# A change to a kernel

A Trainium2 kernel in raw Bass. Each change is traced through the code before it is run; then its result is given, and at the end why.

## The inputs

From the reference program:

~~~python
D_MODEL = 1024
BATCH = 1
SEQ = 512
DEPTH = 2
N_MIXERS = 2
PLE_DIM = 256
CONV_DIM = D_MODEL
CONV_WIDTH = 31
HEAD_DIM = 64
HEADS_PER_GROUP = 8
DILATION_GROUPS = ((128, 1), (512, 4), (2048, 16))
N_GROUPS = len(DILATION_GROUPS)
QKV_DIM = N_GROUPS * HEADS_PER_GROUP * HEAD_DIM
ATTN_OUT_DIM = HEADS_PER_GROUP * HEAD_DIM
BLOCK = 128
ROPE_THETA = 500000.0
ROT_DIM = HEAD_DIM // 4
EPS = 1e-6
NEG_INF = -1e30
N_CONV_LAYERS = (DEPTH + 1) // 2
N_ATTN_LAYERS = DEPTH // 2
OUT_SCALE = (2.0 * DEPTH) ** -0.5
PLE_SCALE = 0.5
DEPTH_2 = 1
CHUNK = 64
ATT_HEADS = 8
ATT_KV_HEADS = 2
ATT_HEAD_DIM = 64
IDX_HEADS = 8
IDX_HEAD_DIM = 64
TOPK_MAX = 256
Q_BLOCK = 128
MLSTM_HEADS = 4
MLSTM_QK_DIM = 64
MLSTM_V_DIM = 128
CONV_WIDTH_2 = 4
MIX_A = ATT_HEADS * ATT_HEAD_DIM
MIX_B = MLSTM_HEADS * MLSTM_V_DIM
D_FF = 2816
D_IN = sum(SPLIT_WIDTHS)
_drawn_inputs = setup_inputs
def setup_inputs(seed=0):
    out = dict(first_inputs(seed))
    for name, value in second_inputs(seed + 1).items():
        if name != "x":
            out[name + "_2"] = value
    return out
def setup_inputs(seed=0):
    import zlib
    import numpy as np
    out = dict(_drawn_inputs(seed))
    spreads = {}
    factors = {'norm_g': 7.191,
     'conv_dw_b': 5.406,
     'conv_ln_g': 8.0,
     'conv_ln_b': 8.0,
     'attn_q_norm': 8.0,
     'attn_k_norm': 8.0,
     'ple_norm_g': 33.731,
     'ffn1_norm_2': 5.276,
     'mix_norm_2': 3.849,
     'q_norm_2': 94.389,
     'k_norm_2': 92.637,
     'idx_k_norm_2': 112.232,
     'conv_b_2': 28.871,
     'b_i_2': 200.0,
     'b_f_2': 39.472,
     'm_head_norm_2': 64.0,
     'ffn2_norm_2': 23.702}
    for name, (base, spread) in spreads.items():
        noise = np.random.default_rng([zlib.crc32(name.encode()), seed]).standard_normal(out[name].shape)
        drawn = base * np.exp(spread * noise) if base else spread * noise
        out[name] = __import__('jax').numpy.asarray(drawn.astype(out[name].dtype))
    for name, factor in factors.items():
        out[name] = (out[name] * factor).astype(out[name].dtype)
    return out
~~~

## The kernel

This version passes the check below. Parts that the changes do not touch are left out, as marked.

~~~python
from collections import defaultdict
from contextlib import ExitStack, contextmanager
import numpy as np
import concourse.bass as bass
from concourse import mybir
P = 128
S = 512
D = 1024
KC = D // P
RING = 4
AHEAD = 3
EPS = 1e-6
# ... lines 13 to 43 left out
READS = (8, 8, 8, 8, 40, 4, 8, FF, 8, 28, 16, 4, 8, FF, 8)
TILES = (25, 4, 8, 8, 40, 4, 8, 2 * FF, 24, 28, 16, 4, 8, 2 * FF, 24)
TILES0 = [sum(TILES[:n]) for n in range(15)]
READ0 = [4 + sum(READS[:n]) for n in range(15)]
# ... lines 48 to 71 left out
    def up(self, sem, by=1):
# ... lines 73 to 76 left out
        before = dict(self.n)
# ... lines 78 to 90 left out
V_TILES = (7, 8, 9)
SUM_SLOT = {t + 1: n for n, t in enumerate(QK_TILES)}
V_SLOT = {t + 1: g for g, t in enumerate(V_TILES)}
# ... lines 94 to 115 left out
def build(nc, weights, x_in, ple_in, pos_in, params_in, consts_in, masks_in, out, spill):
    ctx = ExitStack()
    with ctx:
# ... lines 119 to 198 left out
        read_out = sem("read_out")
# ... lines 200 to 270 left out
        def begin(k, stage):
            k.n[tile_done], k.n[read_out] = TILES0[stage], READ0[stage]
# ... lines 273 to 276 left out
                if v and s not in (tile_done, read_out, "prep", "tile") and s not in landed + lo_landed:
# ... lines 278 to 357 left out
        def _(sp):
# ... lines 359 to 374 left out
            for m in range(KC):
                sp.wait_ge(read_out, READ0[LAST] + m + 1)
# ... lines 377 to 379 left out
        def _(pool):
# ... lines 381 to 412 left out
            for c in range(4):
                for j in range(SLOTS):
                    if j in QK_TILES:
# ... lines 416 to 418 left out
                        pool.wait_ge(read_out, READ0[4] + SLOTS * c + j + 1)
# ... lines 420 to 429 left out
        def _(act):
# ... lines 431 to 442 left out
                    act.wait_ge(tile_done, k.at("prep", 1 - RING))
# ... lines 444 to 448 left out
            def prep():
                prep_hi()
                prep_low()
            def prep_rates(tiles, **more):
                return {"prep": tiles, **{landed[s]: 4 * tiles for s in range(RING)}}
# ... lines 454 to 483 left out
            def new_x(m, n, hi, gain, made, order=None):
                act.wait_ge(made, k.up(made))
                if hi is not None:
                    for j in range(m, m + n):
                        dst, src = hi[:, j, :], X[:, j, :]
                        if order is not None:
                            dst, src = residues(dst), order(src)
                        act.activation(dst, src, ACT.Copy, scale=col(gain, j)).then_inc(split_hi, 1)
# ... lines 492 to 502 left out
            def ple(hi, gain, order=None):
# ... lines 504 to 506 left out
                for u in range(KC):
# ... lines 508 to 513 left out
                    new_x(u, 1, hi, gain, x_new, order)
            def adds_to_x(parts, hi, gain, squared=True, between=None, keep=False):
                for u in range(KC):
# ... lines 517 to 520 left out
                    if squared:
                        new_x(u, 1, hi, gain, read_out)
# ... lines 523 to 582 left out
                                   scale=col("taps", 32 * c + CONV_W - 1 - t)).then_inc(taps_begun, 1)
                copy(cv_yh[:, c % 2, PAD:PAD + S], cv_a[:, c % 2, :])
                act.activation(cv_yl[:, c % 2, PAD:PAD + S].bitcast(F32R), cv_a[:, c % 2, :], ACT.Copy, scale=-1.0)\
                    .then_inc(y_hi, 1)
                k.up(y_hi)
                prep()
                if c < KC - 1:
                    make_diag(c)
                prep()
                if c < KC - 1:
                    conv_gate(c + 1)
                    prep()
                if c in PLE_AT:
                    m = PLE_AT.index(c)
                    act.wait_ge(ple_loaded, 32)
                    copy(pl_hi[:, m, :], pl_raw[:, m, :])
                    act.activation(pl_lo[:, m, :].bitcast(F32R), pl_raw[:, m, :], ACT.Copy, scale=-1.0)\
                        .then_inc(ple_hi, 1)
                act.wait_ge(tile_done, CONV_DONE["g", c])
                act.activation(cv_G[:, c, :], ps[:, 4, :], ACT.Silu).then_inc(gate_out, 1)
                k.up(gate_out)
            prep()
            prep()
            k.up(y_done, KC)
            stage_end(act, "act", k, 0)
            begin(k, 1)
            def projected(t):
                act.wait_ge(tile_done, k.up(tile_done))
                for q in range(2):
                    at = 4 * (t % 2) + 2 * q
                    src = ps[:, 4 * (t == 2) + 2 * q:4 * (t == 2) + 2 * q + 2, :]
                    dst = pl_P0[:, at:at + 2, :] if t < 2 else (pl_half, pl_raw)[t - 2][:, 2 * q:2 * q + 2, :]
                    copy(dst, src).then_inc(read_out, 1)
                    k.up(read_out)
                if t >= 2:
                    act.wait_ge(read_out, k.at(read_out))
                    act.dma_start(spill[:, 4 * (t - 2):4 * (t - 2) + 4, :], (pl_half, pl_raw)[t - 2][:, :, :])\
                        .then_inc(spilled, 16)
            k.up(pe_out)
            logs()
            act.wait_ge(y_done, k.at(y_done))
            projected(0)
            for c in range(KC):
                act.wait_ge(n_done, k.up(n_done))
                square(cv_Y[:, c, :])
                if c == 3:
                    prep()
            guess(7, 1.0 / D, sq_used, KC)
            for c in range(KC + 1):
                if c < KC:
                    act.wait_ge(tmp_done, k.up(tmp_done))
                    act.activation(sq[:, c % 2, :], tmp[:, c % 2, :], ACT.Silu, bias=col("ln_b", c))\
                        .then_inc(act_out, 1)
                    k.up(act_out)
                if c:
                    split(H_hi[:, c - 1, :], src=cv_Y[:, c - 1, :])
                if c == 1:
                    projected(1)
# ... lines 641 to 647 stand in the diff
            begin(k, 2)
            def angles(u):
                if u == KC - 1:
                    act.wait_ge(angles_done, 2)
# ... lines 652 to 658 stand in the diff
            ple(H_hi, "norm_g1", by_residue)
            stage_end(act, "act", k, 3)
            begin(k, 4)
            act.wait_ge(spilled, 32)
            act.dma_start(at_mask[:, :, :], masks_in).then_inc(mask_loaded, 16)
            k.up(dve_out)
            normed = k.n[n_done]
            def exps(a, n):
                for u in pair_units(n):
                    act.wait_ge(m_done, UNITS * a + u + 1)
                    st, probs = at_st[:, u % 4, :], unit_home(a, u)
                    act.activation(probs, probs, ACT.Exp, bias=st[:, 1:2], accum_out=st[:, 2:3]).then_inc(e_done, 1)
            def turned_out(a, n):
                used = UNITS * a + 2 * n - 2 * (a == 3 and n > 0)
                if used:
                    act.wait_ge(o_done, used)
                for u in pair_units(n):
                    act.wait_ge(t_done, UNITS * a + u + 1)
                    turned = ps[:, turned_bank(u), :]
                    bands = turned[:, 0:2 * (P + HALF_BAND)].rearrange("p (h x) -> p h x", h=2)[:, :, 0:P]
                    home = turned_home(a, u)
                    copy(home[:, 0:NQ * HEAD].rearrange("p (b h q) -> p h b q", h=2, q=QB),
                         bands.rearrange("p h (b q) -> p h b q", q=QB))
                    copy(home[:, NQ * HEAD:PT_COLUMNS], turned[:, WINDOW:S]).then_inc(pt_done, 1)
            def values_out(pair, v):
                act.wait_ge(v_turned, GROUPS * pair + v + 1)
                copy(at_V[:, 3 * (pair % 2) + v, :], ps[:, 1, :]).then_inc(v_copied, 1)
            for c in range(4):
                a = c - 1
                for j in range(SLOTS):
                    if c == 0 and j == 0:
                        prep()
                        logs()
                        guess(4, 1.0 / D)
                    if j - 1 in SUM_SLOT:
                        k.up(sq_used)
                        guess_var()
                    if j == 9:
                        values_out(c, 0)
                        exps(c, 0)
                    if a >= 0:
                        if j < 2:
                            values_out(a, 1 + j)
                        if j in (0, 2, 4, 6):
                            turned_out(a, j // 2)
                        if j in (1, 3, 5):
                            exps(a, (j + 1) // 2)
                        if j == 8:
                            split(at_Yh[:, a, :], 0)
                    if c or j:
                        prep()
                    k.up(tile_done)
                    k.up(read_out)
                    if j == GATE_TILE:
                        act.wait_ge(read_out, k.at(read_out))
                        act.activation(at_SG[:, c % 2, :], at_SG[:, c % 2, :], ACT.Silu).then_inc(gated, 1)
                        k.up(gated)
                        logs()
                    elif j in V_TILES:
                        pass
                    else:
                        if j == 0 and c:
                            act.wait_ge(read_out, k.at(read_out, -1))
                        act.wait_ge(tile_done, k.at(tile_done))
                        raw = at_raw[:, 6 * (c % 2) + QK_TILES.index(j), :]
                        copy(raw, ps[:, slot_bank(j), :]).then_inc(read_out, 1)
                        act.wait_ge(read_out, k.at(read_out))
                        square(raw)
            values_out(3, 1)
            turned_out(3, 0)
            exps(3, 1)
            values_out(3, 2)
# ... lines 731 to 736 stand in the diff
            attention_over(k, unit=(m_done, e_done, t_done, pt_done, o_done), chunk=(n_done,))
            stage_end(act, "act", k, 4)
            begin(k, 5)
# ... lines 740 to 746 stand in the diff
            stage_end(act, "act", k, 6)
            begin(k, 7)
            ffn_up()
            stage_end(act, "act", k, 7)
            begin(k, 8)
            act.wait_ge(restored, 16)
            adds_to_x(3, H_hi, "mix", keep=True)
            stage_end(act, "act", k, 8)
            begin(k, 9)
            prep()
            logs()
            guess(4, 1.0 / D)
            prep()
            for c in range(KC):
                split(N_hi[:, c, :], c % 2)
                if c == 3:
                    prep()
            prep()
            k.up(tile_done, RAW_TILES)
            k.up(read_out, RAW_TILES)
            def exps(u):
                n = P * (SPARSE_UNITS[u][2] + 1)
                act.wait_ge(m_done, k.up(m_done))
                act.activation(ds_P[:, u % 2, 0:n], ds_P[:, u % 2, 0:n], ACT.Exp, bias=ds_st[:, u, 1:2],
                               accum_out=ds_st[:, u, 2:3]).then_inc(e_done, 1)
                k.up(e_done)
            for t in range(13):
                if t == 2:
                    act.wait_ge(small_turned, 1)
                    act.activation(IW[:, :, 0:8], ps[:, 4, :].rearrange("p (b r) -> p b r", r=P)[:, :, 0:8],
                                   ACT.Copy, scale=(HEAD ** -0.5) * (8 ** -0.5)).then_inc(small_copied, 1)
                if t == 2:
                    act.wait_ge(conv_done, t - 1)
                    act.activation(ml_U[:, t - 2, :], ml_h[:, :], ACT.Silu).then_inc(xc_done, 1)
                if t == 6:
                    act.wait_ge(gates_in, 1)
                    logs()
                    link(act.activation(ml_m[0:MH, :], ml_g[:, 1, :], ACT.Abs))
                    link(act.activation(ml_m[0:MH, :], ml_m[0:MH, :], ACT.Exp, scale=-1.0))
                    act.activation(ml_m[0:MH, :], ml_m[0:MH, :], ACT.Ln, bias=1.0).then_inc(logs_done, 1)
                if t == IDX_TILE + 2:
                    guess(4, 1.0 / HEAD, sq_used)
                if t == 10:
                    act.wait_ge(small_turned, 2)
                    copy(ml_cT[:, :, 0:4], ps[:, 4, 0:16].rearrange("p (b h) -> p b h", h=4)).then_inc(small_copied, 1)
                if t == 12:
                    act.wait_ge(v_turned, V0 + 1)
                    copy(ml_U[:, 4, :], ps[:, 5, :]).then_inc(v_copied, 1)
                if t > RAW_TILES:
                    prep()
                if t >= 10:
                    n = P * (t - 8)
                    for h in range(8):
                        act.wait_ge(pe_out, k.up(pe_out))
                        if h >= 2 or t > 10:
                            act.wait_ge(dve_out, k.up(dve_out))
                        act.activation(ds_P[:, h % 2, 0:n], ps[:, 6 + h % 2, 0:n], ACT.Relu).then_inc(act_out, 1)
# ... lines 804 to 915 left out
            begin(k, 11)
            for m in range(4):
                act.activation(gate_a(2 * m, 2), gate_a(2 * m, 2), ACT.Sigmoid).then_inc(gated, 1)
                k.up(gated)
            for m in range(4):
                prep()
                act.wait_ge(tmp_done, k.up(tmp_done))
                copy(m_hi[:, 2 * m:2 * m + 2, :], mb[:, 2 * m:2 * m + 2, :]).then_inc(split_hi, 1)
                k.up(split_hi)
                if m == 1:
                    act.dma_start(X[:, 4:8, :], spill[:, 4:8, :]).then_inc(x_back, 16)
            stage_end(act, "act", k, 11)
            begin(k, 12)
            adds_to_x(1, H_hi, "ffn2")
            stage_end(act, "act", k, 12)
            begin(k, 13)
            ffn_up()
            stage_end(act, "act", k, 13)
            begin(k, 14)
            adds_to_x(3, None, None, squared=False)
            stage_end(act, "act", k, 14)
        @block.vector
        def _(dve):
            k = Counts()
            k.up(x_summed)
            def link(instr):
                instr.then_inc(dve_chain, 1)
                dve.wait_ge(dve_chain, k.up(dve_chain))
            def prep():
                k.up("prep")
            def prep_rates(tiles):
                return {"prep": tiles}
            def newton(bank, scale, to, made=None, times=1):
                k.up(x_totalled if made is None else made, times)
                dve.wait_ge(ln_done, k.up(ln_done))
                link(dve.tensor_scalar(var[:, :], ps[:, bank, :], scale, EPS, ALU.mult, ALU.add))
                dve.wait_ge(r0_done, k.up(r0_done))
                refine(to)
            def refine(to):
                link(dve.tensor_tensor(to[:, :], r0[:, :], r0[:, :], ALU.mult))
                link(dve.scalar_tensor_tensor(to[:, :], to[:, :], -0.5, var[:, :], ALU.mult, ALU.mult))
                dve.scalar_tensor_tensor(to[:, :], to[:, :], 1.5, r0[:, :], ALU.add, ALU.mult).then_inc(rs_done, 1)
                dve.wait_ge(rs_done, k.up(rs_done))
            def head_var(bank):
                dve.wait_ge(sq_used, k.up(sq_used))
                dve.scalar_tensor_tensor(var[:, :], ps[:, bank, :], 1.0 / HEAD, ex[:, :], ALU.mult, ALU.add)\
                    .then_inc(var_done, 1)
                dve.wait_ge(var_done, k.up(var_done))
            def head_newton():
                dve.wait_ge(r0_done, k.up(r0_done))
                refine(rs)
            def sum_x(n=1):
                dve.wait_ge(x_squared, k.up(x_squared))
                for j in range(n):
                    src = r0[:, :] if n == 1 else sq[:, j, :]
                    instr = dve.tensor_tensor(var[:, :], var[:, :], src, ALU.add)
                    if j < n - 1:
# ... lines 973 to 979 stand in the diff
                        dst, src, high = lo[:, j, :], X[:, j, :], hi[:, j, :].bitcast(F32)
                        if order is not None:
                            dst, src, high = residues(dst), order(src), residues(high)
# ... lines 983 to 989 stand in the diff
                dve.wait_ge(made, k.up(made))
            def split(dst, src, hi):
                dve.wait_ge(split_hi, k.up(split_hi))
                dve.tensor_tensor(dst, src, hi.bitcast(F32), ALU.subtract).then_inc(split_lo, 1)
                k.up(split_lo)
            def normed(gain, hi=H_hi, lo=H_lo, between=()):
                for c in range(KC + 1):
                    if c < KC:
                        if c >= 2:
                            dve.wait_ge(split_lo, k.at(split_lo))
                        dve.scalar_tensor_tensor(tmp[:, c % 2, :], X[:, c, :], col(gain, c), rx[:, :], ALU.mult,
                                                 ALU.mult).then_inc(tmp_done, 1)
                        k.up(tmp_done)
                    if c:
                        split(lo[:, c - 1, :], tmp[:, (c - 1) % 2, :], hi[:, c - 1, :])
                    if c in between:
                        between[c]()
            def ple(pl_P, hi, lo, gain, order=None):
                prep()
                newton(4, 1.0 / D, rx)
                link(dve.memset(var[:, :], 0.0))
                for u in range(KC):
                    if u:
                        prep()
                    v = u % 2
                    dve.wait_ge(tile_done, k.up(tile_done))
                    dve.tensor_tensor(tmp[:, v, :], ps[:, bank_of(k.n["prep"] - AHEAD - 1), :], rx[:, :], ALU.mult)\
# ... lines 1017 to 1026 stand in the diff
                    link(dve.memset(var[:, :], 0.0))
                def aside(u):
                    for _ in range(parts):
                        prep()
                    if u and squared:
                        split_x(u - 1, 1, hi, lo, gain)
                    if between is not None:
                        between(u)
                for u in range(KC):
                    bank = bank_of(k.n["prep"] - AHEAD) if parts == 1 else u % 4
                    if u < len(moved):
                        bank += moved[u]
                    first = parts == 1 and u < KC - 1
                    if not first:
                        aside(u)
                    dve.wait_ge(tile_done, k.up(tile_done, parts))
                    add_x(u, 1, ps[:, bank:bank + 1, :], scale, read_out)
                    if first:
                        aside(u)
                if squared:
                    split_x(KC - 1, 1, hi, lo, gain)
            def ffn_up():
                newton(4, 1.0 / D, rx)
                with k.repeat(dve, FF // 2, {scaled: 2, read_out: 2, tmp_done: 2, gated: 2, split_hi: 2, split_lo: 2,
                                             tile_done: 4, **prep_rates(4)}) as i:
                    for j in range(2):
                        prep()
                        dve.wait_ge(tile_done, k.up(tile_done))
                        dve.tensor_tensor(sq[:, j, :], ps[:, bank_of(k.n["prep"] - AHEAD - 1), :], rx[:, :],
                                          ALU.mult).then_inc(scaled, 1)
                        k.up(scaled)
                        prep()
                        dve.wait_ge(tile_done, k.up(tile_done))
                        dve.tensor_tensor(tmp[:, j, :], ps[:, bank_of(k.n["prep"] - AHEAD - 1), :], rx[:, :],
                                          ALU.mult).then_inc(read_out, 1)
                        dve.wait_ge(read_out, k.up(read_out))
                        dve.wait_ge(gated, k.up(gated))
                        dve.tensor_tensor(tmp[:, j, :], sq[:, j, :], tmp[:, j, :], ALU.mult).then_inc(tmp_done, 1)
                        k.up(tmp_done)
                        split(chunk(mid_lo, 2 * i + j), tmp[:, j:j + 1, :], chunk(mid_hi, 2 * i + j))
            for _ in range(4):
                dve.drain().then_inc(read_out, 1)
            dve.drain().then_inc(x_summed, 1)
            begin(k, 0)
            for y in (cv_yh, cv_yl):
                dve.memset(y[:, :, 0:PAD].bitcast(F32), 0.0)
            dve.memset(ones, 1.0).then_inc(ones_made, 1)
            for q, t in ((0, cv_a), (1, cv_acc)):
                dve.wait_ge(x_loaded[q], 16)
                x = X[:, 2 * q:2 * q + 2, :]
                link(dve.tensor_tensor(t[:, :, :], x, x, ALU.mult))
                dve.tensor_tensor(t[:, 0, :], t[:, 0, :], t[:, 1, :], ALU.add).then_inc(first_summed, 1)
            prep()
            prep()
            dve.wait_ge(par_loaded, 16)
            newton(7, 1.0 / D, rx, first_totalled)
            normed("norm_g0")
            prep()
# ... lines 1085 to 1111 left out
                        dve.wait_ge(taps_begun, 2 * c + n + 1)
                        continue
                    w = col("taps", 32 * c + CONV_W - 1 - t)
                    acc = running_sums(c)[:, n % 2, t:S]
                    if n > 3:
                        dve.wait_ge(dve_chain, k.at(dve_chain, -1))
                    dve.scalar_tensor_tensor(acc, a[:, 0:S - t], w, acc, ALU.mult, ALU.add).then_inc(dve_chain, 1)
                    k.up(dve_chain)
            add_sums(KC - 1)
            add_diag(KC - 1)
            for _ in range(TILES[0] + AHEAD - 1 - k.n["prep"]):
                prep()
            k.up(gate_out, KC)
            stage_end(dve, "dve", k, 0)
            begin(k, 1)
            dve.wait_ge(pe_out, k.up(pe_out))
            for c in range(KC):
                dve.scalar_tensor_tensor(cv_Y[:, c, :], ps[:, 6, :], -1.0 / D, cv_Y[:, c, :], ALU.mult, ALU.add)\
                    .then_inc(n_done, 1)
                k.up(n_done)
                if c in (3, 6):
                    prep()
            prep()
            newton(7, 1.0 / D, rs, sq_used, KC)
            for c in range(KC + 2):
                if c < KC:
                    dve.scalar_tensor_tensor(tmp[:, c % 2, :], cv_Y[:, c, :], col("ln_g", c), rs[:, :], ALU.mult,
                                             ALU.mult).then_inc(tmp_done, 1)
                    k.up(tmp_done)
                if 0 <= c - 1 < KC:
                    dve.wait_ge(act_out, k.up(act_out))
                    dve.tensor_tensor(cv_Y[:, c - 1, :], sq[:, (c - 1) % 2, :], cv_G[:, c - 1, :], ALU.mult)\
                        .then_inc(tmp_done, 1)
                    k.up(tmp_done)
                if c >= 2:
                    split(H_lo[:, c - 2, :], cv_Y[:, c - 2, :], H_hi[:, c - 2, :])
                if c == 3:
                    prep()
            k.up(read_out, 8)
            stage_end(dve, "dve", k, 1)
            begin(k, 2)
            def angles(u):
                ang, n, part = rp[:, 1, :], rp[:, 2, :], rp[:, 3, :]
                if u == 1:
                    dve.wait_ge(pos_loaded, 16)
                    link(dve.tensor_copy(residues(part), by_residue(rp[:, 0, :].bitcast(I32))))
                    link(dve.tensor_scalar(ang, part, col("inv_freq"), None, ALU.mult))
                if u in (2, 4):
                    dst, turn = ((at_C[:, :], 0.0), (rp[:, 4, :], 0.25))[u == 4]
                    link(dve.tensor_scalar(n, ang, 1.0 / (2 * np.pi), turn, ALU.mult, ALU.add))
                    link(dve.tensor_scalar(n, n, ROUND, None, ALU.add))
                    link(dve.tensor_scalar(n, n, ROUND, None, ALU.subtract))
                    link(dve.scalar_tensor_tensor(dst, n, -TURN[0], ang, ALU.mult, ALU.add))
                if u in (3, 5):
                    dst, shift = ((at_C[:, :], 0.0), (rp[:, 4, :], float(np.pi / 2)))[u == 5]
                    link(dve.tensor_scalar(dst, dst, shift, None, ALU.add))
                    for turn_part in TURN[1:]:
# ... lines 1169 to 1174 stand in the diff
            ple(pl_P0, H_hi, H_lo, "norm_g1", by_residue)
            stage_end(dve, "dve", k, 3)
            begin(k, 4)
            dve.wait_ge(spilled, 32)
            dve.wait_ge(angles_used, 2)
            dve.memset(at_pair[:, :, :], 0.0)
            for j in range(2):
                link(dve.tensor_tensor(at_st[:, 0, j:j + 1], col(("q_pair", "k_pair")[j]), col("turn"), ALU.mult))
            dve.tensor_scalar(at_T[:, 0, :], at_C[:, :], col("k_norm"), None, ALU.mult)
            dve.tensor_scalar(at_T[:, 1, :], at_S[:, :], at_st[:, 0, 1:2], None, ALU.mult)
            link(dve.tensor_scalar(at_C[:, :], at_C[:, :], col("q_norm"), None, ALU.mult))
            link(dve.tensor_scalar(at_S[:, :], at_S[:, :], at_st[:, 0, 0:1], None, ALU.mult))
            dve.drain().then_inc(dve_out, 1)
            k.up(dve_out)
            def gate(a):
                dve.wait_ge(o_done, UNITS * (a + 1))
                dve.wait_ge(gated, silus + a + 1)
                dve.tensor_tensor(by_residue(tmp[:, 0, :]), residues(ps[:, 6, :]), residues(at_SG[:, a % 2, :]),
                                  ALU.mult)\
                    .then_inc(tmp_done, 1)
                k.up(tmp_done)
                split(at_Yl[:, a, :], tmp[:, 0, :], at_Yh[:, a, :])
            def masked_pair(a, n):
                if a == 0 and n == 0:
                    dve.wait_ge(mask_loaded, 16)
                dve.wait_ge(s_done, PAIRS * a + n + 1)
                for u in pair_units(n):
                    st = at_st[:, u % 4, :]
                    link(dve.tensor_tensor_reduce(
                        out=unit_home(a, u), in0=ps[:, score_bank(a, u), :], in1=at_mask[:, unit_rows(u)[1], :],
                        scale=HEAD ** -0.5, scalar=TAKEN, op0=ALU.add, op1=ALU.max, accum_out=st[:, 0:1]))
                    dve.tensor_scalar(st[:, 1:2], st[:, 0:1], -1.0, None, ALU.mult).then_inc(m_done, 1)
            def normal_pair(a, n):
                for u in pair_units(n):
                    st, probs = at_st[:, u % 4, :], unit_home(a, u)
                    dve.wait_ge(e_done, UNITS * a + u + 1)
                    link(dve.reciprocal(st[:, 3:4], st[:, 2:3]))
                    dve.tensor_scalar(probs, probs, st[:, 3:4], None, ALU.mult).then_inc(p_done, 1)
            silus = k.n[gated]
            k.up(gated, 4)
            for c in range(4):
                a = c - 1
                for j in range(SLOTS):
                    pair = (c, 0) if j == 9 else (a, (j + 1) // 2) if a >= 0 and j in (1, 3, 5) else None
                    if j - 1 in SUM_SLOT:
                        head_var(1)
                    if pair is not None:
                        masked_pair(*pair)
                    prep()
                    if c == 0 and j == 0:
                        newton(4, 1.0 / D, rx)
                        link(dve.tensor_scalar(ex[:, :], var[:, :], EPS, None, ALU.mult))
                    if j - 1 in SUM_SLOT:
                        head_newton()
                    if pair is not None:
                        normal_pair(*pair)
                    if j - 1 in SUM_SLOT:
# ... lines 1232 to 1265 left out
            for m in range(4):
                if m == 3:
                    split_x(4, 2, G_hi, G_lo, "ple_g1")
# ... lines 1269 to 1272 left out
                if m:
                    split_x(6 if m == 3 else 2 * m - 2, 2, G_hi, G_lo, "ple_g1")
# ... lines 1275 to 1389 left out
            for s_ in range(15):
# ... lines 1391 to 1424 left out
                if s_ - 1 in HEAD_SUMS:
                    kind, m = HEAD_SUMS[s_ - 1]
                    head_newton()
                    if kind == "c":
                        src, gain = dsa_chunk(m)
                        dve.scalar_tensor_tensor(src, src, col(gain), rs[:, :], ALU.mult, ALU.mult)\
# ... lines 1431 to 1506 left out
        def _(pe):
# ... lines 1508 to 1528 left out
            def two_tiles(banks, hi, lo, arriving, order, first_done=None):
# ... lines 1530 to 1532 left out
                for which, b in order:
# ... lines 1534 to 1538 left out
                    for q, (w, x) in enumerate(((wh, hi), (wh, lo), (wl, hi))):
# ... lines 1540 to 1573 left out
            def blocks(hi, lo, n=KC, at=0, first=0):
                return [(first + b, hi[:, at + b, :], lo[:, at + b, :]) for b in range(n)]
            def single(hi, lo, arriving=None, least=0, between=None):
                pe.wait_ge(read_out, max(least, k.at(read_out, -3)))
                tile([(bank_of(k.n["tile"]), True, True, blocks(hi, lo))], arriving, between=between)
                k.up(read_out)
            def pair(hi, lo, arriving=None):
                pe.wait_ge(read_out, k.at(read_out, -1))
                for n in range(2):
                    tile([(bank_of(k.n["tile"]), True, True, blocks(hi, lo))], None if n else arriving)
# ... lines 1584 to 1598 left out
            def ple(hi, lo, late, filling, least=(0,) * KC):
                pe.wait_ge(read_out, max(least[1], k.at(read_out, -2)))
                two_tiles([bank_of(k.n["tile"] + n) for n in range(2)], hi, lo, arrivals(), held_back(late, filling), norm)
                k.up(read_out, 2)
                for u in range(2, KC):
                    single(hi, lo, None, least[u])
# ... lines 1605 to 1615 left out
            def up():
# ... lines 1617 to 1623 left out
                with k.repeat(pe, FF // 2 - 1, {"tile": 4, read_out: 2, **{lo: 16 for lo in lo_landed}}):
# ... lines 1625 to 1645 left out
            for c in range(KC):
                if c + 1 < KC:
                    a = 2 * ((c + 1) % 2)
                    if c:
                        pe.wait_ge(read_out, READ0[0] + c)
# ... lines 1651 to 1680 left out
            project(0, 0, READ0[1])
# ... lines 1682 to 1694 left out
            project(1, 0, READ0[1] + 2)
            pe.wait_ge(rs_done, k.at(rs_done))
            project(2, 4, READ0[1])
            project(3, 0, READ0[1] + 4)
            stage_end(pe, "pe", k, 1)
            begin(k, 2)
            pe.wait_ge(read_out, READ0[1] + 6)
            two_tiles((4, 5), H_hi, H_lo, arrivals(), by_turns())
            k.up(read_out, 2)
            for u in range(2, KC):
                single(H_hi, H_lo, None, READ0[2] if u < 6 else 0)
# ... lines 1706 to 1745 left out
                mm.then_inc(s_done, 1)
            def two_values(a, first):
                if first == 0:
                    pe.wait_ge(v_copied, GROUPS * (a + 1))
                    if a:
                        pe.wait_ge(split_lo, gated_out + a)
                pe.wait_ge(pt_done, UNITS * a + first + 2)
                r = unit_rows(first)[1]
                for b in (4, 5, 0, 1, 2, 3):
                    for u in (first, first + 1):
                        rows = unit_rows(u)[0]
                        g, v = (0, b) if b < 4 else (b - 3, r)
                        q0, q1 = BAND[b]
                        mm = pe.matmul(ps[rows, 6, r * P + q0:r * P + q1],
                                       at_V[:, 3 * (a % 2) + g, v * P + rows.start:v * P + rows.stop],
                                       turned_home(a, u)[:, BAND_AT[b]:BAND_AT[b] + q1 - q0], start=b == 4, stop=b == 3,
                                       skip_group_check=True)
                        if b == 3:
                            mm.then_inc(o_done, 1)
            def turn_probs(a, u):
                pe.wait_ge(p_done, UNITS * a + u + 1)
                probs = unit_home(a, u)
                for n, b in enumerate((1, 0, 2, 3)):
                    mm = pe.transpose(ps[:, turned_bank(u), n * P:(n + 1) * P], probs[:, b * P:(b + 1) * P], ident)
                mm.then_inc(t_done, 1)
            def turn_pair(a, n):
                if UNITS * a + 2 * n:
                    pe.wait_ge(pt_done, UNITS * a + 2 * n)
                for u in pair_units(n):
                    turn_probs(a, u)
            def turn_values(c, g):
                pe.wait_ge(read_out, k.at(read_out, 0 if (c, g) == (3, 2) else -1))
                if g == 0:
                    pe.wait_ge(var_done, len(QK_TILES) * (c + 1))
                else:
                    pe.wait_ge(v_copied, GROUPS * c + g)
                for b in range(NQ):
                    v = value_rows(c, g)
                    mm = pe.transpose(ps[:, 1, b * P:(b + 1) * P], v[:, b * P:(b + 1) * P], ident)
                mm.then_inc(v_turned, 1)
            def first_projection(n, pairs):
                s = (k.n["tile"] + n // 2) % RING
                for b in pairs:
                    at = (4 * (n % 2) + b) * P
                    wh, wl = w_hi[:, s, at:at + P], w_lo[:, s, at:at + P].bitcast(F32R)
                    for q, (w, x) in enumerate(((wh, at_Yh), (wh, at_Yl), (wl, at_Yh))):
                        mm = pe.matmul(ps[:, n, :], w, x[:, b, :], start=b == 0 and q == 0, stop=b == 3 and q == 2,
                                       skip_group_check=True)
                return mm
            for c in range(4):
                a = c - 1
                for j in range(SLOTS):
                    first = c == 0 and j == 0
                    pe.wait_ge(read_out, k.at(read_out, -1))
                    tile([(slot_bank(j), True, True, blocks(H_hi, H_lo))], arrivals() if first else None)
                    k.up(read_out)
                    if first:
                        pe.wait_ge(x_summed, k.at(x_summed))
# ... lines 1804 to 1809 stand in the diff
                        if c == 3:
                            pair_scores(3, 1)
                        turn_pair(c, 0)
                    if a >= 0:
                        if j in (0, 2, 4):
                            pair_scores(a, 1 + j // 2)
                        if j in (1, 3, 5):
                            two_values(a, j - 1)
                            turn_pair(a, (j + 1) // 2)
                        if j == 6:
# ... lines 1820 to 1827 stand in the diff
                            pe.wait_ge(var_done, n)
                        if j == 1 and c:
                            pe.wait_ge(v_copied, GROUPS * c)
                        sum_squares(0, 1, 1, head_ones)
            pe.wait_ge(read_out, k.at(read_out, -1))
            for n in range(2):
                s = (k.n["tile"] + n) % RING
                pe.wait_ge(lo_landed[s], k.n[lo_landed[s]] + 16)
            first_projection(0, range(3))
            turn_values(3, 2)
            pair_scores(3, 2)
            two_values(3, 0)
            turn_pair(3, 1)
            pair_scores(3, 3)
            first_projection(1, range(3))
            turn_pair(3, 2)
            two_values(3, 2)
            turn_pair(3, 3)
            two_values(3, 4)
            two_values(3, 6)
            attention_over(k, unit=(m_done, p_done, t_done, pt_done, o_done), pair=(s_done,), chunk=(r0_done, rs_done, n_done, var_done))
            k.up(split_lo, 4)
            stage_end(pe, "pe", k, 4)
            begin(k, 5)
            for n in (2, 3):
                first_projection(n, range(3))
            pe.wait_ge(split_lo, k.at(split_lo))
            for n in range(4):
                mm = first_projection(n, (3,))
                if n % 2:
                    mm.then_inc(tile_done, 1)
            for _ in range(2):
                k.up(lo_landed[k.n["tile"] % RING], 16)
                k.up("tile")
                k.up(read_out)
            for m in range(2, 4):
                pe.wait_ge(read_out, k.at(read_out, -1))
                tile([(2 * (m % 2) + n, True, True, blocks(at_Yh, at_Yl, n=4, first=4 * n)) for n in range(2)])
                k.up(read_out)
            squared(4)
            k.up(split_lo, KC)
            stage_end(pe, "pe", k, 5)
            begin(k, 6)
            ple(G_hi, G_lo, 4, 4, [READ0[6] - 1] * 2 + [READ0[6]] * 2 + [0] * 4)
            stage_end(pe, "pe", k, 6)
            begin(k, 7)
            up()
            stage_end(pe, "pe", k, 7)
            begin(k, 8)
            down(READ0[8], bank_of(TILES0[8] - 2))
            squared()
            k.up(split_lo, KC)
            stage_end(pe, "pe", k, 8)
            begin(k, 9)
            def turn_values(h, bank):
                pe.wait_ge(read_out, k.at(read_out, -1))
                if h:
                    pe.wait_ge(v_copied, V0 + h)
                for b in range(NQ):
                    mm = pe.transpose(ps[:, bank, b * P:(b + 1) * P], ml_U[:, 4 + h, b * P:(b + 1) * P], ident)
                mm.then_inc(v_turned, 1)
# ... lines 1889 to 1905 left out
            for t in range(13):
                if t == RAW_TILES:
                    k.up(split_lo, KC)
                if t < RAW_TILES:
                    single(H_hi, H_lo, None if t else arrivals(), READ0[9] - 3 + bank_of(k.n["tile"]))
                elif t == RAW_TILES:
                    pe.wait_ge(read_out, max(READ0[9] - 3 + bank_of(k.n["tile"]), k.at(read_out, -2)))
# ... lines 1913 to 1944 left out
                if t >= 11:
                    turn_values(t - 11, 5)
# ... lines 1947 to 1957 left out
            for s_ in range(15):
# ... lines 1959 to 1966 left out
                if s_ < 2:
                    turn_values(2 + s_, 7)
# ... lines 1969 to 2066 left out
            pe.wait_ge(read_out, max(READ0[12] - 1, k.at(read_out, -2)))
            two_tiles([bank_of(k.n["tile"] + n) for n in range(2)], m_hi, m_lo, arrivals(2), held_back(2, 4))
            k.up(read_out, 2)
            for u in range(2, KC):
                single(m_hi, m_lo, None, READ0[12] - 1 if u < 4 else 0)
# ... lines 2072 to 2078 left out
            down(READ0[14], bank_of(TILES0[14] - 2))
# ... lines 2080 to 2209 left out
    which, key_res, key_l = (v.reshape(1, 1, WINDOW) for v in np.meshgrid(np.arange(2), np.arange(4), np.arange(QB), indexing="ij"))
# ... lines 2211 to 2223 left out
~~~

## The check

Each version is built for the chip and then run in the instruction-level simulator with its race detector on. The run must end, and the outputs must be finite and agree with the reference within bounds. A version can fail by a data race, a semaphore race, a deadlock, NaN or inf, wrong values, a read of memory that it has not written, or a refusal by the build. The simulator fills memory that was never written with NaN and refuses most reads of bytes that still belong to an earlier tile.

## Change 1, to the kernel above

~~~diff
--- before.py
+++ after.py
@@ -641,7 +641,9 @@
                     prep()
                 if c == 4:
                     projected(2)
-                if c == 7:
+                if c == 5:
+                    prep()
+                if c == KC:
                     projected(3)
                     act.dma_start(rp[:, 0, :].bitcast(I32), pos_in.to_broadcast([P, S])).then_inc(pos_loaded, 16)
             stage_end(act, "act", k, 1)
@@ -652,7 +654,6 @@
                     act.activation(at_S[:, :], at_C[:, :], ACT.Sin).then_inc(angles_used, 1)
                     act.wait_ge(angles_used, 1)
                     act.activation(at_C[:, :], rp[:, 4, :], ACT.Sin).then_inc(angles_used, 1)
-            prep()
             adds_to_x(1, G_hi, "ple_g0", between=angles)
             stage_end(act, "act", k, 2)
             begin(k, 3)
@@ -731,6 +732,7 @@
             exps(3, 2)
             turned_out(3, 1)
             exps(3, 3)
+            prep()
             turned_out(3, 2)
             turned_out(3, 3)
             split(at_Yh[:, 3, :], 0)
@@ -740,7 +742,8 @@
             act.dma_start(pl_P1[:, :, :], spill).then_inc(restored, 16)
             for m in range(4):
                 new_x(2 * m, 2, G_hi, "ple_g1", read_out)
-                prep()
+                if m < 3:
+                    prep()
             stage_end(act, "act", k, 5)
             begin(k, 6)
             ple(H_hi, "ffn1")
@@ -973,7 +976,7 @@
                         link(instr)
                 instr.then_inc(x_summed, 1)
                 dve.wait_ge(x_summed, k.up(x_summed))
-            def split_x(m, n, hi, lo, gain, order=None):
+            def split_x(m, n, hi, lo, gain, order=None, summed=True):
                 if hi is not None:
                     for j in range(m, m + n):
                         dve.wait_ge(split_hi, k.up(split_hi))
@@ -983,7 +986,8 @@
                         dve.scalar_tensor_tensor(dst, src, col(gain, j), high, ALU.mult, ALU.subtract)\
                             .then_inc(split_lo, 1)
                         k.up(split_lo)
-                sum_x(n)
+                if summed:
+                    sum_x(n)
             def add_x(m, n, src, scale, made):
                 dve.scalar_tensor_tensor(X[:, m:m + n, :], src, scale, X[:, m:m + n, :], ALU.mult, ALU.add)\
                     .then_inc(made, 1)
@@ -1017,10 +1021,11 @@
                         .then_inc(read_out, 1)
                     k.up(read_out)
                     if u:
-                        split_x(u - 1, 1, hi, lo, gain, order)
+                        split_x(u - 1, 1, hi, lo, gain, order, summed=u < KC - 1)
                     dve.wait_ge(gated, k.up(gated))
                     link(dve.tensor_tensor(tmp[:, v, :], sq[:, v, :], pl_P[:, u, :], ALU.mult))
                     add_x(u, 1, tmp[:, v:v + 1, :], 1.0, x_new)
+                sum_x()
                 split_x(KC - 1, 1, hi, lo, gain, order)
             def adds_to_x(parts, scale, hi, lo, gain, squared=True, between=None, moved=()):
                 if squared:
@@ -1169,6 +1174,7 @@
                         link(dve.scalar_tensor_tensor(dst, n, -turn_part, dst, ALU.mult, ALU.add))
                     dve.tensor_scalar(dst, dst, PI, -PI, ALU.min, ALU.max).then_inc(angles_done, 1)
             prep()
+            dve.wait_ge(read_out, READ0[2])
             adds_to_x(1, 1.0, G_hi, G_lo, "ple_g0", between=angles, moved=(4, 4))
             stage_end(dve, "dve", k, 2)
             begin(k, 3)
@@ -1804,6 +1810,8 @@
                         pe.matmul(residues(ps[:, 4, :]), ones, by_residue(var[:, :]), start=True, stop=True)\
                             .then_inc(x_totalled, 1)
                         k.up(x_totalled)
+                    if j in V_SLOT:
+                        turn_values(c, V_SLOT[j])
                     if j == 8:
                         pair_scores(c, 0)
                     if j == 9:
@@ -1820,8 +1828,6 @@
                             two_values(a, 2 * PAIRS - 2)
                         if j == 0:
                             turn_values(a, 2)
-                    if j in V_SLOT:
-                        turn_values(c, V_SLOT[j])
                     if j in SUM_SLOT:
                         n = len(QK_TILES) * c + SUM_SLOT[j]
                         if n:
~~~

### Trace

**Step 1. Hunks in order.**
1. ACT stage 1: `projected(3)` and the `rp` position DMA move from `c == 7` to `c == KC`; a `prep()` appears at `c == 5`. Touches banks 0-3, `pl_raw`, `read_out`, `spilled`, `pos_loaded`, weight ring.
2. ACT stage 2: one `prep()` removed.
3. ACT stage 4 tail: a `prep()` between `exps(3, 3)` and `turned_out(3, 2)`.
4. ACT stage 5: the `prep()` of m = 3 removed.
5. DVE `split_x`: argument `summed`, default True.
6. DVE `ple`: the sum of chunk 6 moves past `add_x(7)`. Touches `var`, `r0`, `x_squared`, `x_summed`.
7. DVE stage 2: new `dve.wait_ge(read_out, READ0[2])`.
8. PE stage 4: `turn_values(c, V_SLOT[j])` moves ahead of `pair_scores` and `turn_pair`. Touches bank 1, `v_turned`, `v_copied`.

**Step 2. Constants.** READ0 is 4, 12, 20, 28, 36, 76. TILES0 is 0, 25, 29, 37, 45, 85, 89. In stage 1 each `projected(t)` raises `read_out` by two: 14, 16, 18, 20. PE waits 16 before `project(3, 0, ...)`, 18 before stage 2's banks 4 and 5, and at least `READ0[2]` = 20 for u = 2 to 5.

**Step 3. Can DVE's stage 2 increments mix with ACT's last two of stage 1?** ACT's `split(H_hi[:, 7, :])` now precedes `projected(3)`. PE can therefore finish the tile in bank 4 with `read_out` at 18. An `add_x` from DVE would then raise it to 19, and ACT's `act.wait_ge(read_out, 20)` before the spill, or PE's wait of 20, could be met by a foreign increment. Hunk 7 makes DVE wait for 20 first. Only ACT feeds that count in stage 1, so the mix is excluded.

**Step 4. Does that wait form a cycle?** ACT's `projected(3)` needs `tile_done` 29. PE's `project(3)` needs `read_out` 16, already given at `c == 1`. By then DVE has issued all its stage 1 work. Nothing ACT needs before `projected(3)` lies behind DVE's new wait; at c = 8 ACT needs only the last `tmp_done`, produced in DVE's stage 1 loop. No cycle.

**Step 5. Banks and buffers of the later `projected(3)`.** It reads banks 0-3. PE writes 4 and 5 at 18, and enters the others only at 20. DVE reads with `moved=(4, 4)`, after 20. The `rp` load starts later than before, and its reader `angles(1)` waits `pos_loaded` 16. DVE's own `rp` writes follow that wait, at u = 1 and later. `spilled` 32 is still awaited at stage 4.

**Step 6. The prep at `c == 5`.** ACT's prep of tile p waits `tile_done` for p - 3. ACT's stage 0 total is left out; the AHEAD scheme puts it at 28, or at most one more. The preps at `c == 3` and at `c == 1` of the next loop bring 30, or 31 with one more. The new one is then tile 30 or 31; tile 30 needs 27, which is tiles 25 and 26, awaited by `projected(0)` and `projected(1)`. One tile more would need 28, and `projected(2)` at c = 4 has already waited for that. The removed prep of stage 2 had the same number, so later counts agree.

**Step 7. The prep in the stage 4 tail: can it wait for a stage 5 tile?** This would be fatal, since tile 85 needs `at_Yh[:, 3]`, which ACT writes afterwards. DVE's bookkeeping: 27 after stage 0, 31 after stage 1, 40 after stage 2, 48 after stage 3. Its `bank_of(k.n["prep"] - AHEAD - 1)` selects tile 37 at 41, so this count matches the tiles. With ACT on 48, forty slots give 88. Prep of tile 88 waits 85: the forty stage 4 tiles, all issued by PE before its tail. It fills slot 0, last used by tile 84. `first_projection` reads slots 85 % 4 = 1 and 2, so no live weights are overwritten. ACT's own hidden preps are left out, but its old stage 5 run 88-91 reaches 92 = 89 + 3, consistent.

**Step 8. Stage 5 preps.** m = 0, 1, 2 now prepare 89, 90, 91 and need 86, 87, 88. `new_x` m follows an addition that used tile 85 + m, so 86 + m is already reached. Slot 1 is released by the `tile_done` after the (3,) parts of n = 0 and 1. Stage 6 begins at 92 as before.

**Step 9. `ple` on DVE, last trips.** At u = 6 chunk 5 is split and summed. At u = 7 chunk 6 is split only, then `gated`, `add_x(7)`, `sum_x()`, `split_x(7)`. Does ACT need the sum of chunk 6 to give `gated` for chunk 7? ACT's square of chunk 6 into `r0` needs the release from chunk 5's sum, which precedes. The gate of chunk 7 needs the `read_out` issued before. ACT's square of chunk 7 overwrites `r0` and needs the release from chunk 6's sum; that sum needs only the square of chunk 6. `split_x(7)` then awaits `split_hi`, which `new_x` emits ahead of its square. The exact `r0` wait is in left-out lines, but the sequence of `x_summed` values is unchanged. Eight sums occur, in the same order, each chunk once. `add_x(7)` writes only X[7] while ACT reads X[6]. The default leaves other `split_x` callers alone.

**Step 10. PE j = 8.** `turn_values(c, 0)` awaits `read_out` through tile 7 and `var_done` 6(c+1). Is either behind `pair_scores(c, 0)`? The last `head_var` comes at DVE's j = 8 at the latest, ahead of `masked_pair(c, 0)` at j = 9, the first consumer of that `s_done`. So neither is. Bank 1's last sums are read before `var_done`, so overwriting is ordered.

**Step 11. PE j = 9.** `turn_values(c, 1)` awaits tile 8's read and `v_copied` 3c + 1. ACT runs `values_out(c, 0)` first at j = 9, before `exps(c, 0)`. Ahead of it stands `split(at_Yh[:, a, :], 0)` at j = 8, fed by `gate(a)`, whose `o_done` PE completed at j = 6. Tile 8 is read in DVE's j = 8, before the pair work of j = 9. So the earlier position does not wait on `turn_pair(c, 0)`, or for c = 3 on `pair_scores(3, 1)`.

**Step 12. Could scores or turned probabilities share bank 1?** The bank functions are left out. In the old order the scores and `turn_pair` were followed by a value transpose with no wait for their readers, which a shared bank would have made a race. With distinct banks, exchanging the issue order changes no data. `v_turned` and `v_copied` keep their order 3c+1, 3c+2, 3c+3, and `turn_values(a, 2)` still awaits 3a + 2. Operands and shapes are those already used, so no legality question arises.

**Step 13. Weighing.** No fault is found. The riskiest new access is ACT's late `projected(3)`, whose shared `read_out` count is protected by `dve.wait_ge(read_out, READ0[2])`; next is the stage 4 tail prep, closed by 88 - 3 = 85. ACT's hidden prep totals keep some doubt, with a deadlock as the alternative. The forecast is a pass.

Verdict before the run: it passes the check (chance of passing: 86 in 100).

### Result

The version passed the check. It also gave the right result on a Trainium2 chip.

## Why change 1 passed

A near version failed with a semaphore race:

~~~text
SemaphoreRace: DVE (I-3945) increments semaphore 125:read_out from 20 to 21 and is not ordered after Activation (I-1268)'s wait for it >= 20, which can be met by Activation (I-1265) (incremented it to 19), Activation (I-1266) (incremented it to 20) and also by Activation (I-1265) (incremented it to 19) and this update: on hardware the wait may pass after either.
~~~

From that version to this one:

~~~diff
--- before.py
+++ after.py
@@ -1175,4 +1175,5 @@
                     dve.tensor_scalar(dst, dst, PI, -PI, ALU.min, ALU.max).then_inc(angles_done, 1)
             prep()
+            dve.wait_ge(read_out, READ0[2])
             adds_to_x(1, 1.0, G_hi, G_lo, "ple_g0", between=angles, moved=(4, 4))
             stage_end(dve, "dve", k, 2)
~~~

The riskiest move puts `projected(3)` at `c == KC`, after ACT's `split(H_hi[:, c - 1, :], src=cv_Y[:, c - 1, :])` for chunk 7. At `c == 7`, its wait for 20 came before that split, and no stage 2 tile finishes without chunk 7. That order used to keep DVE's stage 2 increments of `read_out` behind ACT's wait.

Now PE needs only `pe.wait_ge(read_out, READ0[1] + 6)`, which is 18, and the split. It can then finish the tile in bank 4 while ACT still owes two increments. DVE's `add_x(u, 1, ps[:, bank:bank + 1, :], scale, read_out)` would raise the same count.

`dve.wait_ge(read_out, READ0[2])`, with READ0[2] = 4 + 8 + 8 = 20, holds DVE back until both ACT copies have counted. The near version differs only by lacking that line. Its message names DVE (I-3945) raising 125:read_out from 20 to 21, unordered with Activation (I-1268)'s wait for 20, which could be met by I-1265 plus the DVE update in place of I-1266.

The deciding rule comes from the message: a wait must not be reachable by a set of increments that has an uncounted one in place of one it counts. On hardware the early pass would let the `spill` DMA start before the second copy into `pl_raw` had finished; that harm is likely, not run.

The trace in hindsight. The forecast was right for the true cause. Step 3 decided it: it named the mix of DVE's increment with ACT's last two and the line that excludes it, and the near version's message confirms it.

Step 4's "By then DVE has issued all its stage 1 work" is false of `c == 1`, the point just named: DVE's loop runs to c = 9, and its last split waits for ACT's chunk 7. The no-cycle finding stands, because that split precedes `projected(3)`.

The counts 48, 88, 85 and 92 recount correctly. Step 6's start of 28 or one more, step 9's `r0` wait, step 11's tile 8 read and step 12's bank functions rested on left-out lines; the pass settles these doubts for the simulator, and the chip run gave the right result.

To carry over. When an engine's last increments of a shared semaphore move past the data that lets another engine start the next stage, check that the other engine's own first increment is ordered after the full count or after the wait for it.
